# One transformer block: sparse attention, state-space branch and routed experts

A Trainium2 kernel in Tile, and a series of changes to it. Each change is traced through the code, then its result is given.

The kernel normalises 256 tokens, transposes them, and multiplies them by 37 of 53 weight chunks; the other 16 serve the branch and output projections. Each chunk is split into a high and a low part, and three matmul passes per k step are summed in PSUM. Generators interleave these chunks with top-64 sparse attention and with the state-space branch, whose gated outputs are merged, projected and added to the input. A router then picks two experts per token, and eight groups of four experts gather up to 32 tokens per expert, run gate, up and down matmuls, and accumulate in four PSUM tiles seeded with the residual. Expert weights are fetched ahead into tagged slots that earlier tiles release; tokens beyond 32 per expert take a conditional loop at the end. The scheduler derives the waits between engines from tile accesses, and where all slots of a tag are taken, a tile waits until an earlier tile of that tag has been released.

## The inputs

The reference program's inputs, by name, type and shape:

~~~text
x: float32 [1, 256, 1024]
attn_norm: float32 [1, 1024]
w_in: float32 [1, 1024, 9320]
q_norm: float32 [1, 64]
k_norm: float32 [1, 64]
idx_k_norm: float32 [1, 64]
conv_w: float32 [1, 4, 3072]
conv_b: float32 [1, 3072]
dt_bias: float32 [1, 32]
a_log: float32 [1, 32]
d_skip: float32 [1, 32]
ssd_norm: float32 [1, 2048]
w_attn_branch: float32 [1, 1024, 1024]
w_ssd_branch: float32 [1, 2048, 1024]
w_out: float32 [1, 1024, 1024]
ffn_norm: float32 [1, 1024]
w_route_group: float32 [1, 1024, 4]
b_route_group: float32 [1, 4]
w_route_expert: float32 [1, 1024, 32]
b_route_expert: float32 [1, 32]
w_gate: float32 [1, 4, 8, 1024, 256]
w_up: float32 [1, 4, 8, 1024, 256]
w_down: float32 [1, 4, 8, 256, 1024]
~~~

## The kernel

This version passes the check below.

~~~python
import math
from contextlib import ExitStack
import numpy as np
import concourse.bass as bass
import concourse.tile as tile
from concourse import mybir
from concourse.bass import ds
from concourse._compat import with_exitstack
F32 = mybir.dt.float32
F32R = mybir.dt.float32r
BF16 = mybir.dt.bfloat16
I32 = mybir.dt.int32
AF = mybir.ActivationFunctionType
ALU = mybir.AluOpType
AX = mybir.AxisListType
PSUM = bass.MemoryType.PSUM
P = 128
T = 256
D = 1024
KD = 8
HD = 64
EPS = 1e-6
NSLOT = 32
SENT = -3.3e38
NEGI = -3.0e38
RSQ = float(0x5F3759DF)
C_LAYOUT = {}
def _const_layout():
    off = 0
    for name, w in (
        ("cbm", 256), ("tri", 128), ("ii", 32), ("cos", 32), ("sin", 32),
        ("gio", 4), ("sio", 32),
        ("convw", 96), ("convb", 24), ("snorm", 16), ("dskip", 16),
        ("qn", 64), ("kn", 64), ("ikn", 64), ("dtb", 32), ("alog", 32), ("br", 36),
    ):
        C_LAYOUT[name] = (off, off + w)
        off += w
    return off
NCONST = _const_layout()
@with_exitstack
def block_kernel(ctx, tc, xin, idn, ngain, cpack, late, wsm, win, wbr, wgu, wdn, out, dbg=None):
    nc = tc.nc
    pe, act, dve, pool = nc.tensor, nc.scalar, nc.vector, nc.gpsimd
    cst = ctx.enter_context(tc.tile_pool(name="cst", bufs=1))
    big = ctx.enter_context(tc.tile_pool(name="big", bufs=1, side="right"))
    pmm = ctx.enter_context(tc.tile_pool(name="pmm", bufs=3, space=PSUM))
    t1 = ExitStack()
    paux = t1.enter_context(tc.tile_pool(name="paux", bufs=2, space=PSUM))
    def bigt(shape, dt, name, tag="L"):
        if tag == "X":
            return xp.tile(shape, dt, tag="X", name=name)
        return big.tile(shape, dt, tag=tag, bufs=NBUF[tag], name=name)
    def dump(name, ap):
        if dbg is not None and name in dbg:
            nc.sync.dma_start(dbg[name], ap)
    ident = cst.tile([P, P], F32, name="ident")
    act.dma_start(ident, idn)
    x_sb = bigt([P, 2, D], F32, "x_sb", "V")
    for t in range(2):
        nc.sync.dma_start(x_sb[:, t, :], xin[t * P:(t + 1) * P, :])
    n1 = ExitStack()
    n1p = n1.enter_context(tc.tile_pool(name="n1", bufs=1))
    ng = n1p.tile([P, D], F32, name="ng")
    act.dma_start(ng, ngain)
    cp = cst.tile([P, NCONST], F32, name="cp")
    def C(name):
        a, b = C_LAYOUT[name]
        return cp[:, a:b]
    def rsqrt(pl, v, n, tagp):
        i1 = pl.tile([P, n], I32, tag=tagp + "i", name=tagp + "i")
        y = pl.tile([P, n], F32, tag=tagp + "y", name=tagp + "y")
        a = pl.tile([P, n], F32, tag=tagp + "a", name=tagp + "a")
        dve.tensor_scalar(i1, v.bitcast(I32), 1, None, op0=ALU.arith_shift_right)
        dve.tensor_scalar(y.bitcast(I32), i1, -1.0, RSQ, op0=ALU.mult, op1=ALU.add)
        for _ in range(3):
            dve.tensor_mul(a, y, y)
            dve.scalar_tensor_tensor(a, a, -0.5, v, op0=ALU.mult, op1=ALU.mult)
            dve.scalar_tensor_tensor(y, a, 1.5, y, op0=ALU.add, op1=ALU.mult)
        return y
    hT = (bigt([P, KD, T], F32R, "hT_hi"), bigt([P, KD, T], F32R, "hT_lo"))
    hx = n1p.tile([P, 2, D], F32, name="hx")
    for t in range(2):
        ss = n1p.tile([P, 1], F32, name=f"ss{t}")
        act.activation(hx[:, t, :], x_sb[:, t, :], AF.Square, accum_out=ss)
        dve.tensor_scalar(ss, ss, 1.0 / D, EPS, op0=ALU.mult, op1=ALU.add)
        r = rsqrt(n1p, ss, 1, f"r{t}")
        dve.scalar_tensor_tensor(hx[:, t, :], x_sb[:, t, :], r, ng, op0=ALU.mult, op1=ALU.mult)
        for k4 in range(2):
            ps = paux.tile([P, 4, P], F32, tag="x", name="ps_h")
            ks = slice(4 * k4, 4 * k4 + 4)
            for kk in range(4):
                k = 4 * k4 + kk
                pe.transpose(ps[:, kk, :], hx[:, t, k * P:(k + 1) * P], ident)
            act.copy(hT[0][:, ks, t * P:(t + 1) * P], ps)
            dve.tensor_sub(hT[1][:, ks, t * P:(t + 1) * P], ps, hT[0][:, ks, t * P:(t + 1) * P].bitcast(F32))
    n1.close()
    act.dma_start(cp, cpack)
    def load_split(src, width, name, tags):
        raw = bigt([P, KD, width], F32, name + "_raw", tags[0])
        nc.sync.dma_start(raw, src)
        hl = []
        if tags[1] == "A":
            full = [bigt([P, KD, width], F32R, f"{name}_{x}", "A") for x in ("hi", "lo")]
        for i in range(2):
            ks = slice(4 * i, 4 * i + 4)
            if tags[1] == "A":
                hi, lo = (x[:, ks] for x in full)
            else:
                hi, lo = (bigt([P, 4, width], F32R, f"{name}_{x}", "S") for x in ("hi", "lo"))
            act.copy(hi, raw[:, ks])
            n = KSP[i]
            if n:
                dve.tensor_sub(lo[:, :n], raw[:, 4 * i:4 * i + n], hi[:, :n].bitcast(F32))
            if n < 4:
                pool.tensor_sub(lo[:, n:], raw[:, 4 * i + n:4 * i + 4], hi[:, n:].bitcast(F32))
            hl.append((hi, lo))
        return hl
    wsrc = [(wsm, P)] + [(win[i], 256) for i in range(36)] + [(wbr[i], 256) for i in range(16)]
    wready = []
    def next_w():
        i = len(wready)
        while len(wready) < min(len(wsrc), i + 1 + AHEAD) and len(wready) - used[0] < 1 + AHEAD:
            n = len(wready)
            tags = "RA" if n in (2, 5) else "RS"
            wready.append(load_split(wsrc[n][0], wsrc[n][1], f"w{n}", tags))
        used[0] += 1
        return wready[used[0] - 1]
    used = [0]
    PASSES = ((0, 0), (0, 1), (1, 0))
    def mm3(regions):
        for k in range(KD):
            for j, (ps, lhs, rhs) in enumerate(regions):
                for i, (a, b) in enumerate(PASSES):
                    pe.matmul(ps, lhsT=lhs[k][a], rhs=rhs[k][b],
                              start=j == 0 and k == 0 and i == 0,
                              stop=j == len(regions) - 1 and k == KD - 1 and i == 2)
    def pairs(tl, sl):
        return [(tl[0][:, k, sl], tl[1][:, k, sl]) for k in range(KD)]
    def wpairs(w, sl):
        return [(w[k // 4][0][:, k % 4, sl], w[k // 4][1][:, k % 4, sl]) for k in range(KD)]
    hT_all = pairs(hT, slice(0, T))
    ewt, etags = [], []
    def prefetch(tags):
        for tag in tags:
            n = len(ewt)
            if n == 96:
                return
            q, i = divmod(n, 12)
            src = wgu[q, i] if i < KD else wdn[q, i - KD]
            etags.append(tag)
            m = 2 if tag == "S" else 4
            v = []
            for e in range(0, 4, m):
                w = bigt([P, m, 512], F32, f"we{q}_{i}", tag)
                nc.sync.dma_start(w, src[:, e:e + m])
                v += [w[:, j, :] for j in range(m)]
            ewt.append(v)
    def tm_chunk(w, src, name):
        ps = pmm.tile([P, 2, T], F32, tag="mm", name="ps_" + name)
        mm3([(ps[:, t, :], pairs(src, slice(t * P, (t + 1) * P)), wpairs(w, slice(0, T))) for t in range(2)])
        return ps
    def cm_chunk(name, src=hT_all):
        w = next_w()
        ps = pmm.tile([P, 2, T], F32, tag="mm", name="ps_" + name)
        mm3([(ps[:, b, :], wpairs(w, slice(b * P, (b + 1) * P)), src) for b in range(2)])
        return ps
    ssd1 = t1.enter_context(tc.tile_pool(name="ssd1", bufs=1))
    cv = t1.enter_context(tc.tile_pool(name="cv", bufs=2))
    t2 = ExitStack()
    att = t2.enter_context(tc.tile_pool(name="att", bufs=2))
    att1 = t2.enter_context(tc.tile_pool(name="att1", bufs=1))
    cosb = C("cos").rearrange("p (t d) -> p t d", t=2)
    sinb = C("sin").rearrange("p (t d) -> p t d", t=2)
    def qk_chunk(ps, nh, gain, name):
        src = ps.rearrange("p t (h d) -> p t h d", d=HD)
        qn = att.tile([P, 2, 4, HD], F32, tag="qn", name="qn_" + name)[:, :, :nh, :]
        if gain is not None:
            sq = att.tile([P, 2, 4, HD], F32, tag="sm", bufs=3, name="sq_" + name)[:, :, :nh, :]
            act.activation(sq, src, AF.Square)
            ss = att.tile([P, 2, 4], F32, tag="ss", name="ss_" + name)[:, :, :nh]
            dve.tensor_reduce(ss, sq, axis=AX.X, op=ALU.add)
            v = att.tile([P, 8], F32, tag="sv", name="sv_" + name)[:, :2 * nh]
            dve.tensor_scalar(v, ss.rearrange("p t h -> p (t h)") if nh == 4 else ss[:, :, 0],
                              1.0 / HD, EPS, op0=ALU.mult, op1=ALU.add)
            r = rsqrt(att, v, 2 * nh, "qr" if nh == 4 else "ir")
            r4 = r.rearrange("p (t h) -> p t h", h=nh).unsqueeze(3)
            dve.tensor_tensor(qn, src, r4.to_broadcast([P, 2, nh, HD]), op=ALU.mult)
            dve.tensor_tensor(qn, qn, gain.unsqueeze(1).unsqueeze(1).to_broadcast([P, 2, nh, HD]), op=ALU.mult)
        else:
            act.copy(qn, src)
        c4 = cosb.unsqueeze(2).to_broadcast([P, 2, nh, 16])
        s4 = sinb.unsqueeze(2).to_broadcast([P, 2, nh, 16])
        rc = att.tile([P, 2, 4, 16], F32, tag="rc", name="rc_" + name)[:, :, :nh, :]
        rs = att.tile([P, 2, 4, 16], F32, tag="rs", name="rs_" + name)[:, :, :nh, :]
        pool.tensor_tensor(rc, qn[:, :, :, 0:16], c4, op=ALU.mult)
        pool.tensor_tensor(rs, qn[:, :, :, 0:16], s4, op=ALU.mult)
        pool.tensor_tensor(qn[:, :, :, 0:8], rc[:, :, :, 0:8], rs[:, :, :, 8:16], op=ALU.subtract)
        pool.tensor_tensor(qn[:, :, :, 8:16], rc[:, :, :, 8:16], rs[:, :, :, 0:8], op=ALU.add)
        return qn
    def split_stack(qn, nh, name):
        st = att.tile([P, 2, 4, 2, HD], F32R, tag="st", name="st_" + name)[:, :, :nh]
        act.copy(st[:, :, :, 0, :], qn)
        dve.tensor_sub(st[:, :, :, 1, :], qn, st[:, :, :, 0, :].bitcast(F32))
        return st
    def stack_T(dst, h0, st, nh, name):
        for t in range(2):
            ps = paux.tile([P, 4, P], F32, tag="x", name="psT_" + name)
            for h in range(nh):
                pe.transpose(ps[:, h, :], st[:, t, h].rearrange("p a d -> p (a d)").bitcast(F32), ident)
            o = dst[:, h0:h0 + nh, t * P:(t + 1) * P]
            if t == 0:
                act.copy(o, ps[:, :nh, :])
            else:
                dve.tensor_copy(o, ps[:, :nh, :])
    def key_chunk(dst_hi, dst_lo, qn, nh, name):
        sth = att.tile([P, 2, 4, 2, HD], F32R, tag="st", name="sth_" + name)[:, :, :nh]
        stl = att.tile([P, 2, 4, 2, HD], F32R, tag="st", name="stl_" + name)[:, :, :nh]
        for a in range(2):
            act.copy(sth[:, :, :, a, :], qn)
        for a in range(2):
            dve.tensor_sub(stl[:, :, :, a, :], qn, sth[:, :, :, 0, :].bitcast(F32))
        stack_T(dst_hi, 0, sth, nh, name + "h")
        stack_T(dst_lo, 0, stl, nh, name + "l")
    def interleave(chunks, side, per):
        done = 0
        for i, c in enumerate(chunks):
            c()
            while done < per * (i + 1):
                next(side, None)
                done += 1
        for _ in side:
            pass
    iws = att1.tile([P, 2, 8], F32, name="iws")
    dtx = ssd1.tile([P, 2, 32], F32, name="dtx")
    ikT = att1.tile([P, 2, T], F32R, name="ikT")
    iqT = bigt([P, 8, T], F32R, "iqT")
    v_sb = att1.tile([P, 2, 256], F32, name="v_sb")
    def first_chunk():
        w0 = next_w()
        ps = pmm.tile([P, T], F32, tag="mm", name="ps_c0")
        mm3([(ps, wpairs(w0, slice(0, P)), hT_all)])
        return ps
    def first_proc(ps):
        c0 = att.tile([P, T], F32, tag="PT0", name="c0")
        act.copy(c0, ps)
        ps0 = paux.tile([P, 2, P], F32, tag="x", name="ps0")
        for t in range(2):
            pe.transpose(ps0[:, t, :], c0[:, t * P:(t + 1) * P], ident)
        act.activation(iws, ps0[:, :, 64:72], AF.Copy, scale=8 ** -0.5)
        dve.tensor_tensor(dtx, ps0[:, :, 72:104], C("dtb").unsqueeze(1).to_broadcast([P, 2, 32]), op=ALU.add)
        ikn = qk_chunk(ps0[:, :, 0:64], 1, C("ikn"), "ik")
        key_chunk(ikT[:, 0:1, :], ikT[:, 1:2, :], ikn, 1, "ik")
    def iq_proc(ps, c):
        st = split_stack(qk_chunk(ps, 4, None, f"iq{c}"), 4, f"iq{c}")
        stack_T(iqT, 4 * c, st, 4, f"iq{c}")
    bias_t = []
    def index_proc(t):
        nk = P * (t + 1)
        sc = att1.tile([P, nk], F32, name=f"sc{t}")
        for hp in range(4):
            ps = paux.tile([P, 2, T], F32, tag="s", name="ps_i")
            for hh in range(2):
                h = 2 * hp + hh
                for i in range(2):
                    pe.matmul(ps[:, hh, :nk], lhsT=iqT[:, h, t * P:(t + 1) * P], rhs=ikT[:, i, :nk],
                              start=i == 0, stop=i == 1)
            rel = att.tile([P, 2, T], F32, tag="sm", bufs=3, name="rel")[:, :, :nk]
            act.activation(rel, ps[:, :, :nk], AF.Relu, scale=0.125)
            for hh in range(2):
                h = 2 * hp + hh
                if h == 0:
                    dve.tensor_scalar(sc, rel[:, 0, :], iws[:, t, 0:1], None, op0=ALU.mult)
                else:
                    dve.scalar_tensor_tensor(sc, rel[:, hh, :], iws[:, t, h:h + 1], sc, op0=ALU.mult, op1=ALU.add)
            yield
        dve.memset(sc[0:64, nk - 64:nk], NEGI)
        dump(f"sc{t}", sc)
        for r in range(8):
            m8 = att.tile([P, 8], F32, tag="m8", name="m8")
            dve.max(m8, sc)
            dve.match_replace(sc, m8, sc, SENT)
            if r == 3:
                yield
        dve.tensor_scalar(sc, sc, 0.5 * (SENT + NEGI), -1e30, op0=ALU.is_gt, op1=ALU.mult)
        bias_t.append(sc)
        yield
    kT = []
    qT = []
    def k_proc(ps):
        kT.append(bigt([P, 2, 4, T], F32R, "kT"))
        key_chunk(kT[0][:, 0], kT[0][:, 1], qk_chunk(ps, 4, C("kn"), "k"), 4, "k")
    def v_proc(ps):
        act.copy(v_sb, ps)
    def q_proc(ps, c):
        if c % 2 == 0:
            qT.append(bigt([P, 8, T], F32R, f"qT{c // 2}"))
        st = split_stack(qk_chunk(ps, 4, C("qn"), f"q{c}"), 4, f"q{c}")
        stack_T(qT[c // 2], 4 * (c % 2), st, 4, f"q{c}")
    def tm(name):
        return tm_chunk(next_w(), hT, name)
    ta = bigt([P, KD, T], F32, "ta", "G")
    tb = bigt([P, KD, T], F32, "tb", "G")
    def gate(n, c):
        tg = ta if n == "a" else tb
        ps = cm_chunk(f"g{n}{c}")
        act.activation(tg[:, 2 * c:2 * c + 2, :], ps, AF.Tanh, scale=0.5)
    p_c0 = first_chunk()
    p_iq0 = tm("iq0")
    first_proc(p_c0)
    p_iq1 = tm("iq1")
    iq_proc(p_iq0, 0)
    p_k = tm("k")
    iq_proc(p_iq1, 1)
    p_v = tm("v")
    v_proc(p_v)
    k_proc(p_k)
    p_q = tm("q0")
    for c in range(1, 4):
        p_n = tm(f"q{c}")
        q_proc(p_q, c - 1)
        p_q = p_n
    gate("a", 0)
    q_proc(p_q, 3)
    aT = (bigt([P, 8, T], F32R, "aT_hi", "A"), bigt([P, 8, T], F32R, "aT_lo", "A"))
    def attention(t, jp):
        nk = P * (t + 1)
        PTs = []
        for jj in range(2):
            j = 2 * jp + jj
            PT = [att.tile([P, 4, P], F32, tag=f"PT{kt}", name=f"PT{kt}") for kt in range(t + 1)]
            PTs.append(PT)
            for g2 in range(2):
                ps = paux.tile([P, 2, T], F32, tag="s", name="ps_s")
                for gg in range(2):
                    h = 4 * j + 2 * g2 + gg
                    q = qT[h // 8][:, h % 8, t * P:(t + 1) * P]
                    for i in range(2):
                        pe.matmul(ps[:, gg, :nk], lhsT=q, rhs=kT[0][:, i, j, :nk], start=i == 0, stop=i == 1)
                sm = att.tile([P, 2, T], F32, tag="sm", bufs=3, name="sm")[:, :, :nk]
                mx = att.tile([P, 2], F32, tag="mx", name="mx")
                for gg in range(2):
                    dve.tensor_tensor_reduce(out=sm[:, gg, :], in0=ps[:, gg, :nk], in1=bias_t[t], scale=1.0,
                                             scalar=SENT, op0=ALU.add, op1=ALU.max, accum_out=mx[:, gg:gg + 1])
                dve.tensor_scalar(mx, mx, -0.125, None, op0=ALU.mult)
                su = att.tile([P, 2], F32, tag="su", name="su")
                for gg in range(2):
                    act.activation(sm[:, gg, :], sm[:, gg, :], AF.Exp, scale=0.125, bias=mx[:, gg:gg + 1],
                                   accum_out=su[:, gg:gg + 1])
                dve.reciprocal(su, su)
                pool.tensor_tensor(sm, sm, su.unsqueeze(2).to_broadcast([P, 2, nk]), op=ALU.mult)
                pt = paux.tile([P, 2, 2, P], F32, tag="x", name="pt")
                for kt in range(t + 1):
                    for gg in range(2):
                        pe.transpose(pt[:, kt, gg, :], sm[:, gg, kt * P:(kt + 1) * P], ident)
                for kt in range(t + 1):
                    act.copy(PT[kt][:, 2 * g2:2 * g2 + 2, :], pt[:, kt])
                yield
        po = paux.tile([P, 4, P], F32, tag="x", name="po")
        for kt in range(t + 1):
            for jj in range(2):
                j = 2 * jp + jj
                pe.matmul(po[64 * jj:64 * jj + 64], lhsT=v_sb[:, kt, j * HD:(j + 1) * HD], rhs=PTs[jj][kt],
                          start=kt == 0, stop=kt == t)
        o = slice(4 * jp, 4 * jp + 4)
        tok = slice(t * P, (t + 1) * P)
        act.copy(aT[0][:, o, tok], po)
        dve.tensor_sub(aT[1][:, o, tok], po, aT[0][:, o, tok].bitcast(F32))
    def attention_all():
        for t in range(2):
            yield from index_proc(t)
        for t in range(2):
            for jp in range(2):
                yield from attention(t, jp)
    convw, convb = C("convw"), C("convb")
    def conv_silu2(ps, ct, dst):
        acc = cv.tile([P, T], F32, tag="acc", name="acc")
        w = convw[:, 4 * ct:4 * ct + 4]
        act.activation(acc, ps, AF.Identity, scale=w[:, 3:4], bias=convb[:, ct:ct + 1])
        for j in range(1, 4):
            dve.scalar_tensor_tensor(acc[:, j:], ps[:, :T - j], w[:, 3 - j:4 - j], acc[:, j:],
                                     op0=ALU.mult, op1=ALU.add)
        th = cv.tile([P, T], F32, tag="th", name="th")
        act.activation(th, acc, AF.Tanh, scale=0.5)
        dve.scalar_tensor_tensor(dst, th, 1.0, acc, op0=ALU.add, op1=ALU.mult)
    bc = bigt([P, 8, T], F32, "bc")
    def bc_chunk(c):
        ps = cm_chunk(f"bc{c}")
        for b in range(2):
            conv_silu2(ps[:, b, :], 2 * c + b, bc[:, 2 * c + b, :])
    interleave([(lambda n=n, c=c: gate(n, c)) for n, c in
                (("a", 1), ("a", 2), ("a", 3), ("b", 0), ("b", 1), ("b", 2), ("b", 3))]
               + [(lambda c=c: bc_chunk(c)) for c in range(4)], attention_all(), ATT_PER)
    dump("aT_hi", aT[0].bitcast(F32))
    dump("aT_lo", aT[1].bitcast(F32))
    t2.close()
    ssd = t1.enter_context(tc.tile_pool(name="ssd", bufs=2, reuse_waits="tile"))
    ab = ssd1.tile([P, 2, 32], F32, name="ab")
    ex = ssd1.tile([P, 2, 32], F32, name="ex")
    u1 = ssd1.tile([P, 2, 32], F32, name="u1")
    lg = ssd1.tile([P, 2, 32], F32, name="lg")
    dth = ssd1.tile([P, 2, 32], F32, name="dth")
    ea = ssd1.tile([P, 32], F32, name="ea")
    da = ssd1.tile([P, 2, 32], F32, name="da")
    ones = ssd1.tile([P, P], F32, name="ones")
    nacs = ssd1.tile([P, 2, 32], F32, name="nacs")
    ahl = ssd1.tile([P, 2, P], F32R, name="ahl")
    acsT = ssd1.tile([P, T], F32R, name="acsT")
    cb0 = ssd1.tile([P, 4, T], F32, name="cb0")
    cb1 = ssd1.tile([P, 4, P], F32, name="cb1")
    iir = ssd1.tile([P, 32], F32R, name="iir")
    hsk = ssd1.tile([P, 16], F32, name="hsk")
    def ssd_prep():
        act.activation(ab, dtx, AF.Abs)
        act.activation(ex, ab, AF.Exp, scale=-1.0)
        dve.tensor_scalar(u1, ex, 1.0, None, op0=ALU.add)
        act.activation(lg, u1, AF.Ln)
        dve.scalar_tensor_tensor(ab, u1, -1.0, ex, op0=ALU.add, op1=ALU.subtract)
        dve.reciprocal(u1, u1)
        dve.tensor_mul(ab, ab, u1)
        dve.tensor_sub(lg, lg, ab)
        dve.scalar_tensor_tensor(lg, dtx, 0.0, lg, op0=ALU.max, op1=ALU.add)
        dve.tensor_scalar(dth, lg, 0.5, None, op0=ALU.mult)
        act.activation(ea, C("alog"), AF.Exp)
        dve.scalar_tensor_tensor(da, lg, -1.0, ea.unsqueeze(1).to_broadcast([P, 2, 32]), op0=ALU.mult, op1=ALU.mult)
        pool.memset(ones, 1.0)
        ps_c = paux.tile([P, 2, 32], F32, tag="x", name="ps_c")
        pe.matmul(ps_c[:, 0, :], lhsT=C("tri"), rhs=da[:, 0, :], start=True, stop=True)
        pe.matmul(ps_c[:, 1, :], lhsT=ones, rhs=da[:, 0, :], start=True, stop=False)
        pe.matmul(ps_c[:, 1, :], lhsT=C("tri"), rhs=da[:, 1, :], start=False, stop=True)
        act.activation(nacs, ps_c, AF.Copy, scale=-1.0)
        yield
        dve.tensor_scalar(ahl, ident.unsqueeze(1).to_broadcast([P, 2, P]), 0.0, None, op0=ALU.mult)
        act.copy(ahl[:, :, 0:32], ps_c)
        dve.tensor_sub(ahl[:, :, 32:64], ps_c, ahl[:, :, 0:32].bitcast(F32))
        ps_a = paux.tile([P, T], F32, tag="x", name="ps_a")
        for t in range(2):
            pe.transpose(ps_a[:, t * P:(t + 1) * P], ahl[:, t, :].bitcast(F32), ident)
        act.copy(acsT, ps_a)
        yield
        cbm = C("cbm")
        for g in range(4):
            ps = paux.tile([P, 384], F32, tag="x", name="ps_cb")
            pe.matmul(ps[:, 0:256], lhsT=bc[:, g, 0:P], rhs=bc[:, 4 + g, :], start=True, stop=True)
            pe.matmul(ps[:, 256:384], lhsT=bc[:, g, P:T], rhs=bc[:, 4 + g, P:T], start=True, stop=True)
            dve.tensor_tensor(cb0[:, g, :], ps[:, 0:256], cbm, op=ALU.mult)
            dve.tensor_tensor(cb1[:, g, :], ps[:, 256:384], cbm[:, 0:P], op=ALU.mult)
            yield
        dve.tensor_copy(iir, C("ii"))
        dve.tensor_scalar(hsk, C("dskip"), 0.5, None, op0=ALU.mult)
    snorm = C("snorm")
    yT = [(bigt([P, 8, T], F32R, f"yT{i}_hi"), bigt([P, 8, T], F32R, f"yT{i}_lo")) for i in range(2)]
    xs_t, zs_t = {}, {}
    def xs_chunk(g, c):
        if c == 0:
            xs_t[g] = cv.tile([P, 4, T], F32, tag="xs", name=f"xs{g}")
        ps = cm_chunk(f"xs{g}{c}")
        for b in range(2):
            conv_silu2(ps[:, b, :], 8 + 4 * g + 2 * c + b, xs_t[g][:, 2 * c + b, :])
    def z_chunk(g, c):
        if c == 0:
            zs_t[g] = cv.tile([P, 4, T], F32, tag="zs", name=f"zs{g}", bufs=1)
        ps = cm_chunk(f"z{g}{c}")
        for b in range(2):
            th = cv.tile([P, T], F32, tag="th", name="zth")
            act.activation(th, ps[:, b, :], AF.Tanh, scale=0.5)
            dve.scalar_tensor_tensor(zs_t[g][:, 2 * c + b, :], th, 1.0, ps[:, b, :], op0=ALU.add, op1=ALU.mult)
    def group_chunks(g):
        return [(lambda c=c: xs_chunk(g, c)) for c in range(2)] + [(lambda c=c: z_chunk(g, c)) for c in range(2)]
    def ssd_group(g):
        xs, zs = xs_t[g], zs_t[g]
        xdt = ssd.tile([P, 2, 8, HD], F32, tag="xdt", name=f"xdt{g}", bufs=1)
        for t in range(2):
            ps = paux.tile([P, 8, HD], F32, tag="x", name="ps_x")
            for b in range(4):
                pe.transpose(ps[:, 2 * b:2 * b + 2, :].rearrange("p h d -> p (h d)"),
                             xs[:, b, t * P:(t + 1) * P], ident)
            dve.tensor_tensor(xdt[:, t], ps,
                              dth[:, t, 8 * g:8 * g + 8].unsqueeze(2).to_broadcast([P, 8, HD]), op=ALU.mult)
        yield
        yg = ssd.tile([P, 4, T], F32, tag="yg", name=f"yg{g}", bufs=1)
        ps_n = paux.tile([P, 2], F32, tag="n", bufs=1, name="ps_n")
        for q in range(2):
            e01 = ssd.tile([P, 4, T + P], F32, tag="e0", name="e01")
            e0, e1 = e01[:, :, :T], e01[:, :, T:]
            for h2 in range(2):
                ps = paux.tile([P, 2, T], F32, tag="s", name="ps_b")
                for hh in range(2):
                    h = 8 * g + 4 * q + 2 * h2 + hh
                    hq = 2 * h2 + hh
                    pe.matmul(ps[:, hh, :], lhsT=iir[:, h:h + 1].to_broadcast([P, P]), rhs=acsT,
                              start=True, stop=True)
                    act.activation(e0[:, hq, :], ps[:, hh, :], AF.Abs, bias=nacs[:, 0, h:h + 1])
                    act.activation(e1[:, hq, :], ps[:, hh, P:T], AF.Abs, bias=nacs[:, 1, h:h + 1])
            act.activation(e01, e01, AF.Exp, scale=-1.0)
            dve.tensor_tensor(e0, e0, cb0[:, g, :].unsqueeze(1).to_broadcast([P, 4, T]), op=ALU.mult)
            pool.tensor_tensor(e1, e1, cb1[:, g, :].unsqueeze(1).to_broadcast([P, 4, P]), op=ALU.mult)
            yield
            for h2 in range(2):
                py = paux.tile([P, T], F32, tag="x", name="py")
                for hh in range(2):
                    hq = 2 * h2 + hh
                    o = py[64 * hh:64 * hh + 64]
                    pe.matmul(o, lhsT=xdt[:, 0, 4 * q + hq, :], rhs=e0[:, hq, :], start=True, stop=False)
                for hh in range(2):
                    hq = 2 * h2 + hh
                    o = py[64 * hh:64 * hh + 64]
                    pe.matmul(o[:, P:T], lhsT=xdt[:, 1, 4 * q + hq, :], rhs=e1[:, hq, :], start=False, stop=True)
                b = 2 * q + h2
                ct = 4 * g + b
                dve.scalar_tensor_tensor(yg[:, b, :], xs[:, b, :], hsk[:, ct:ct + 1], py, op0=ALU.mult, op1=ALU.add)
                dve.tensor_tensor(yg[:, b, :], yg[:, b, :], zs[:, b, :], op=ALU.mult)
                sq = ssd.tile([P, T], F32, tag="ysq", name="ysq")
                act.activation(sq, yg[:, b, :], AF.Square)
                for t in range(2):
                    pe.matmul(ps_n[:, t:t + 1], lhsT=sq[:, t * P:(t + 1) * P], rhs=ones[:, 0:1],
                              start=b == 0 and t == 0, stop=b == 3 and t == 1)
            yield
        v = ssd.tile([P, 2], F32, tag="nv", name="nv")
        dve.tensor_scalar(v, ps_n, 0.25 / 512, EPS, op0=ALU.mult, op1=ALU.add)
        r = rsqrt(ssd, v, 2, "nr")
        dve.tensor_scalar(r, r, 0.5, None, op0=ALU.mult)
        ps_r = paux.tile([P, T], F32, tag="x", name="ps_r")
        for t in range(2):
            pe.matmul(ps_r[:, t * P:(t + 1) * P], lhsT=r[:, t:t + 1].to_broadcast([P, P]), rhs=ident,
                      start=True, stop=True)
        for b in range(4):
            ct = 4 * g + b
            dve.scalar_tensor_tensor(yg[:, b, :], yg[:, b, :], snorm[:, ct:ct + 1], ps_r, op0=ALU.mult, op1=ALU.mult)
        hi, lo = yT[g // 2]
        o = slice(4 * (g % 2), 4 * (g % 2) + 4)
        act.copy(hi[:, o, :], yg)
        dve.tensor_sub(lo[:, o, :], yg, hi[:, o, :].bitcast(F32))
    aT_all = pairs(aT, slice(0, T))
    def wa_chunk(c):
        ps = cm_chunk("A", aT_all)
        o = slice(2 * c, 2 * c + 2)
        dve.scalar_tensor_tensor(ta[:, o, :], ta[:, o, :], 1.0, ps, op0=ALU.add, op1=ALU.mult)
    interleave(group_chunks(0), ssd_prep(), 1.5)
    for g in range(3):
        interleave(group_chunks(g + 1), ssd_group(g), SSD_PER)
    prefetch("LL")
    interleave([(lambda c=c: wa_chunk(c)) for c in range(4)], ssd_group(3), SSD_PER)
    prefetch("AA")
    for i in range(2):
        dump(f"yT{i}_hi", yT[i][0].bitcast(F32))
        dump(f"yT{i}_lo", yT[i][1].bitcast(F32))
    t1.close()
    mo = ctx.enter_context(tc.tile_pool(name="mo", bufs=1, reuse_waits="tile"))
    mo2 = ctx.enter_context(tc.tile_pool(name="mo2", bufs=2, reuse_waits="tile"))
    xp = ctx.enter_context(tc.tile_pool(name="xp", bufs=NX, reuse_waits="tile"))
    pacc = ctx.enter_context(tc.tile_pool(name="pacc", bufs=1, space=PSUM, reuse_waits="tile"))
    lt = bigt([P, D + 288], F32, "lt", "X")
    act.dma_start(lt, late)
    prefetch("X" * (NX - 1))
    yTs = [pairs(yT[i], slice(0, T)) for i in range(2)]
    mT = None
    for i in range(2):
        if i:
            mT = (bigt([P, KD, T], F32R, "mT_hi"), bigt([P, KD, T], F32R, "mT_lo"))
        for c in range(4):
            ps = cm_chunk("S", yTs[i])
            o = slice(2 * c, 2 * c + 2)
            m = mo2.tile([P, 2, T], F32, tag="y", name="mg")
            dve.scalar_tensor_tensor(m, tb[:, o, :], 1.0, ps, op0=ALU.add, op1=ALU.mult)
            if i == 0:
                pool.tensor_add(ta[:, o, :], m, ta[:, o, :])
            else:
                dve.tensor_add(m, m, ta[:, o, :])
                act.copy(mT[0][:, o, :], m)
                dve.tensor_sub(mT[1][:, o, :], m, mT[0][:, o, :].bitcast(F32))
    prefetch("LLGG")
    fgain = lt[:, 0:D]
    wr = lt[:, D:D + 288].rearrange("p (k n) -> p k n", n=36)
    x1 = x_sb
    xg1 = mo.tile([P, 2, D], F32, name="xg1")
    trs = mo.tile([P, P], BF16, name="trs")
    dve.tensor_sub(trs, C("tri"), ident)
    on16 = mo.tile([P, P], BF16, name="on16")
    pool.memset(on16, 1.0)
    ssq = mo.tile([P, 2, 4], F32, name="ssq")
    ps_lg = pacc.tile([P, 2, 36], F32, tag="acc00", name="ps_lg")
    for c in range(4):
        ps = tm_chunk(next_w(), mT, "o")
        o = slice(256 * c, 256 * c + 256)
        dve.scalar_tensor_tensor(x1[:, :, o], ps, 0.5, x_sb[:, :, o], op0=ALU.mult, op1=ALU.add)
        dve.tensor_tensor(xg1[:, :, o], x1[:, :, o], fgain[:, o].unsqueeze(1).to_broadcast([P, 2, 256]), op=ALU.mult)
        for t in range(2):
            sq = mo2.tile([P, 256], F32, tag="th", name="sqo")
            act.activation(sq, x1[:, t, o], AF.Square, accum_out=ssq[:, t, c:c + 1])
        ps = pacc.tile([P, 2, T], F32, tag="acc01", name="ps_hf")
        for kk in range(2):
            for t in range(2):
                k = 2 * c + kk
                pe.transpose(ps[:, kk, t * P:(t + 1) * P], xg1[:, t, k * P:(k + 1) * P], ident)
        xT = mo2.tile([P, 2, T], F32, tag="y", name="xT")
        act.copy(xT, ps)
        for kk in range(2):
            for t in range(2):
                k = 2 * c + kk
                pe.matmul(ps_lg[:, t, :], lhsT=xT[:, kk, t * P:(t + 1) * P], rhs=wr[:, k, :],
                          start=k == 0 and t == 0, stop=k == KD - 1 and t == 1)
    dump("x1", x1)
    prefetch("R" * NBUF["R"] + "S" * (NBUF["S"] // 2) + "LLX")
    ms = mo.tile([P, 2], F32, name="ms")
    dve.tensor_reduce(ms, ssq, axis=AX.X, op=ALU.add)
    dve.tensor_scalar(ms, ms, 1.0 / D, EPS, op0=ALU.mult, op1=ALU.add)
    r = rsqrt(mo, ms, 2, "fr")
    logit = mo.tile([P, 2, 36], F32, name="logit")
    for t in range(2):
        dve.scalar_tensor_tensor(logit[:, t, :], ps_lg[:, t, :], r[:, t:t + 1], C("br"), op0=ALU.mult, op1=ALU.add)
    dump("logit", logit)
    acc = [[pacc.tile([P, 512], F32, tag=f"acc{t}{n}", name=f"acc{t}{n}") for n in range(2)] for t in range(2)]
    for t in range(2):
        for n in (1, 0):
            pe.matmul(acc[t][n], lhsT=ident, rhs=x1[:, t, 512 * n:512 * n + 512], start=True, stop=False)
    prefetch("V")
    G, E = logit[:, :, 0:4], logit[:, :, 4:36]
    hf = xg1
    for t in range(2):
        act.activation(hf[:, t, :], xg1[:, t, :], AF.Copy, scale=r[:, t:t + 1])
    def bc3(ap, n):
        return ap.unsqueeze(2).to_broadcast([P, 2, n])
    gm = mo.tile([P, 2], F32, name="gm")
    dve.tensor_reduce(gm, G, axis=AX.X, op=ALU.max)
    gv = mo.tile([P, 2, 4], F32, name="gv")
    for t in range(2):
        dve.scalar_tensor_tensor(gv[:, t, :], G[:, t, :], gm[:, t:t + 1], C("gio"), op0=ALU.is_equal, op1=ALU.mult)
    gf = mo.tile([P, 2], F32, name="gf")
    dve.tensor_reduce(gf, gv, axis=AX.X, op=ALU.max)
    for t in range(2):
        dve.tensor_scalar(gv[:, t, :], gv[:, t, :], gf[:, t:t + 1], -1e30, op0=ALU.is_lt, op1=ALU.mult)
    em = mo.tile([P, 2, 32], F32, name="em")
    dve.tensor_tensor(em.rearrange("p t (g e) -> p t g e", g=4), E.rearrange("p t (g e) -> p t g e", g=4),
                      gv.unsqueeze(3).to_broadcast([P, 2, 4, 8]), op=ALU.add)
    m8 = mo.tile([P, 2, 8], F32, name="rm8")
    em2 = mo.tile([P, 2, 32], F32, name="em2")
    v12 = mo.tile([P, 2, 2], F32, name="v12")
    for t in range(2):
        dve.max(m8[:, t, :], em[:, t, :])
    dve.tensor_copy(v12, m8[:, :, 0:2])
    dve.memset(m8[:, :, 2:8], -SENT)
    for t in range(2):
        dve.match_replace(em2[:, t, :], m8[:, t, :], em[:, t, :], SENT)
    sel = mo.tile([P, 2, 32], BF16, name="sel")
    dve.tensor_tensor(sel, em2, em, op=ALU.not_equal)
    ps_rk = pmm.tile([P, 2, 32], F32, tag="mm", name="ps_rk")
    pe.matmul(ps_rk[:, 0, :], lhsT=trs, rhs=sel[:, 0, :], start=True, stop=True)
    pe.matmul(ps_rk[:, 1, :], lhsT=on16, rhs=sel[:, 0, :], start=True, stop=False)
    pe.matmul(ps_rk[:, 1, :], lhsT=trs, rhs=sel[:, 1, :], start=False, stop=True)
    rk = mo.tile([P, 2, 32], F32, name="rk")
    dve.scalar_tensor_tensor(rk, ps_rk, 1.0, sel, op0=ALU.add, op1=ALU.mult)
    sio = C("sio")
    def slots_of(q):
        Dm = mo2.tile([P, 2, 4, NSLOT], F32, tag="Dm", name="Dm")
        for t in range(2):
            dve.tensor_tensor(Dm[:, t], rk[:, t, 4 * q:4 * q + 4].unsqueeze(2).to_broadcast([P, 4, NSLOT]),
                              sio.unsqueeze(1).to_broadcast([P, 4, NSLOT]), op=ALU.is_equal)
        return Dm
    ge = mo.tile([P, 2, 4], F32, name="ge")
    gs = mo.tile([P, 2], F32, name="gs")
    cmb = mo.tile([P, 2, 32], F32, name="cmb")
    pd = mo.tile([P, 2], F32, name="pd")
    dve.tensor_tensor(ge, G, bc3(gm, 4), op=ALU.subtract)
    act.activation(ge, ge, AF.Exp)
    dve.tensor_reduce(gs, ge, axis=AX.X, op=ALU.add)
    dve.tensor_tensor(cmb, em, bc3(v12[:, :, 0], 32), op=ALU.subtract)
    act.activation(cmb, cmb, AF.Exp)
    dve.tensor_sub(pd, v12[:, :, 1], v12[:, :, 0])
    act.activation(pd, pd, AF.Exp)
    dve.scalar_tensor_tensor(pd, pd, 1.0, gs, op0=ALU.add, op1=ALU.mult)
    dve.reciprocal(pd, pd)
    dve.tensor_tensor(cmb, cmb, sel, op=ALU.mult)
    dve.tensor_tensor(cmb, cmb, bc3(pd, 32), op=ALU.mult)
    dump("cmb", cmb)
    cov = mo.tile([P, 2, 32], F32, name="cov")
    cov2 = mo.tile([P, 2, 28], F32, name="cov2")
    dve.scalar_tensor_tensor(cov, rk, float(CAP), cmb, op0=ALU.is_gt, op1=ALU.mult)
    mr = mo.tile([P, 1], F32, name="mr")
    dve.tensor_reduce(mr, rk, axis=AX.XY, op=ALU.max)
    ps_mr = pmm.tile([1, P], F32, tag="mm", name="ps_mr")
    pe.transpose(ps_mr, mr, ident)
    mi = mo.tile([1, 1], I32, name="mi")
    dve.tensor_reduce(mi, ps_mr, axis=AX.X, op=ALU.max)
    def pt_(shape, name):
        return pmm.tile(shape, F32, tag="mm", name=name)
    ring = list(etags)
    for q in range(8):
        while len(ewt) < 12 * (q + 1):
            prefetch(ring[len(ewt) % len(ring)])
        wg, wd = ewt[12 * q:12 * q + KD], ewt[12 * q + KD:12 * q + 12]
        es = slice(4 * q, 4 * q + 4)
        Dm = slots_of(q)
        xg = mo2.tile([P, KD, P], F32, tag="xg", bufs=1, name="xg")
        for k4 in range(2):
            ps = pt_([P, 4, P], "ps_g")
            for kk in range(4):
                k = 4 * k4 + kk
                for t in range(2):
                    pe.matmul(ps[:, kk, :], lhsT=hf[:, t, k * P:(k + 1) * P],
                              rhs=Dm[:, t].rearrange("p e j -> p (e j)"), start=t == 0, stop=t == 1)
            if k4:
                act.copy(xg[:, 4 * k4:4 * k4 + 4, :], ps)
            else:
                dve.tensor_copy(xg[:, 4 * k4:4 * k4 + 4, :], ps)
        dc = mo2.tile([P, 2, 4, NSLOT], F32, tag="dc", name="dc")
        for t in range(2):
            pool.tensor_tensor(dc[:, t], Dm[:, t],
                               cmb[:, t, es].unsqueeze(2).to_broadcast([P, 4, NSLOT]), op=ALU.mult)
        ps = pt_([P, T], "ps_dt")
        for t in range(2):
            pe.transpose(ps[:, t * P:(t + 1) * P], dc[:, t].rearrange("p e j -> p (e j)"), ident)
        dcT = mo2.tile([P, T], F32, tag="dcT", name="dcT")
        act.copy(dcT, ps)
        pgu = pacc.tile([P, 512], F32, tag="pgu", name="pgu")
        for k in range(KD):
            for e in range(4):
                pe.matmul(pgu[32 * e:32 * e + 32, :], lhsT=xg[:, k, 32 * e:32 * e + 32], rhs=wg[k][e],
                          start=k == 0, stop=k == KD - 1, tile_position=(0, 32 * e))
        th = mo2.tile([P, 256], F32, tag="th", name="th")
        act.activation(th, pgu[:, 0:256], AF.Tanh, scale=0.5)
        ac = mo2.tile([P, 256], F32, tag="ac", bufs=1, name="ac")
        dve.scalar_tensor_tensor(ac, th, 1.0, pgu[:, 0:256], op0=ALU.add, op1=ALU.mult)
        dve.scalar_tensor_tensor(ac, pgu[:, 256:512], 0.5, ac, op0=ALU.mult, op1=ALU.mult)
        ps = pt_([P, 2, P], "ps_at")
        for i in range(2):
            pe.transpose(ps[:, i, :], ac[:, i * P:(i + 1) * P], ident)
        aTt = mo2.tile([P, 2, P], F32, tag="aTt", bufs=1, name="aTt")
        dve.tensor_copy(aTt, ps)
        for n in range(2):
            y = mo2.tile([P, 512], F32, tag="y", name="y")
            py = pt_([P, 512], "py")
            for f in range(2):
                for e in range(4):
                    pe.matmul(py[32 * e:32 * e + 32, :], lhsT=aTt[:, f, 32 * e:32 * e + 32],
                              rhs=wd[2 * n + f][e], start=f == 0, stop=f == 1, tile_position=(0, 32 * e))
            if n:
                act.copy(y, py)
            else:
                dve.tensor_copy(y, py)
            for t in range(2):
                pe.matmul(acc[t][n], lhsT=dcT[:, t * P:(t + 1) * P], rhs=y, start=False, stop=q == 7)
    xo = bigt([P, 2, D], F32, "xo")
    for n in range(2):
        for t in range(2):
            o = slice(512 * n, 512 * n + 512)
            if t:
                dve.tensor_copy(xo[:, t, o], acc[t][n])
            else:
                act.copy(xo[:, t, o], acc[t][n])
            (nc.sync if t else act).dma_start(out[t * P:(t + 1) * P, o], xo[:, t, o])
    most = nc.values_load(mi, min_val=0, max_val=T)
    with tc.If(most > CAP):
        hfT = bigt([P, KD, T], F32, "hfT")
        for k2 in range(4):
            ps = pt_([P, 2, T], "ps_ht")
            for kk in range(2):
                for t in range(2):
                    k = 2 * k2 + kk
                    pe.transpose(ps[:, kk, t * P:(t + 1) * P], hf[:, t, k * P:(k + 1) * P], ident)
            act.copy(hfT[:, 2 * k2:2 * k2 + 2, :], ps)
        with tc.For_i(0, 8, 1) as qi:
            for e in range(4):
                w = [bigt([P, 4, 512], F32, f"og{e}_{k4}") for k4 in range(2)]
                for k4 in range(2):
                    nc.sync.dma_start(w[k4], wgu[ds(qi, 1), 4 * k4:4 * k4 + 4, :, e, :].rearrange("o k p n -> p (o k) n"))
                w2 = bigt([P, 4, 512], F32, f"od{e}")
                nc.sync.dma_start(w2, wdn[ds(qi, 1), :, :, e, :].rearrange("o i p n -> p (o i) n"))
                ah = mo2.tile([P, 2, T], F32, tag="xg", bufs=1, name="oah")
                for f in range(2):
                    pg = pt_([P, 2, T], "opg")
                    for i in range(2):
                        for k in range(KD):
                            pe.matmul(pg[:, i, :], lhsT=w[k // 4][:, k % 4, 256 * i + P * f:256 * i + P * f + P],
                                      rhs=hfT[:, k, :], start=k == 0, stop=k == KD - 1)
                    th = mo2.tile([P, T], F32, tag="th", name="oth")
                    act.activation(th, pg[:, 0, :], AF.Tanh, scale=0.5)
                    dve.scalar_tensor_tensor(ah[:, f, :], th, 1.0, pg[:, 0, :], op0=ALU.add, op1=ALU.mult)
                    dve.scalar_tensor_tensor(ah[:, f, :], pg[:, 1, :], 0.5, ah[:, f, :], op0=ALU.mult, op1=ALU.mult)
                for n in range(2):
                    o = slice(512 * n, 512 * n + 512)
                    for t in range(2):
                        py = pt_([P, 512], "opy")
                        for f in range(2):
                            pe.matmul(py, lhsT=ah[:, f, t * P:(t + 1) * P], rhs=w2[:, 2 * n + f, :],
                                      start=f == 0, stop=f == 1)
                        dve.scalar_tensor_tensor(xo[:, t, o], py, cov[:, t, e:e + 1], xo[:, t, o],
                                                 op0=ALU.mult, op1=ALU.add)
            dve.tensor_copy(cov2, cov[:, :, 4:32])
            dve.tensor_copy(cov[:, :, 0:28], cov2)
        for t in range(2):
            nc.sync.dma_start(out[t * P:(t + 1) * P, :], xo[:, t, :])
CAP = NSLOT
KSP = (4, 2)
AHEAD = 1
NX = 4
ATT_PER = 2
SSD_PER = 1.6
NBUF = {"R": 2, "S": 8, "A": 2, "G": 2, "L": 6, "V": 1}
SPLITS = (1024, 256, 256, 512, 64, 8, 2048, 3072, 32, 1024, 1024)
def _kmajor(w, cols):
    return np.ascontiguousarray(w.reshape(-1, P, w.shape[1]).transpose(1, 0, 2)[:, :, cols])
def _bcast(v):
    return np.broadcast_to(np.asarray(v).reshape(1, -1), (P, np.asarray(v).size))
def _cols(v):
    return np.asarray(v).reshape(-1, P).T
def prep(inp):
    f = np.float32
    inp = {k: np.asarray(v) for k, v in inp.items()}
    off = dict(zip(("q", "k", "v", "iq", "ik", "iw", "z", "xbc", "dt", "ga", "gb"),
                   np.concatenate([[0], np.cumsum(SPLITS)[:-1]])))
    w_in = inp["w_in"][0]
    def rng(name, a, n):
        return np.arange(off[name] + a, off[name] + a + n)
    wsm = _kmajor(w_in, np.concatenate([rng("ik", 0, 64), rng("iw", 0, 8), rng("dt", 0, 32)]))
    wsm = np.pad(wsm, ((0, 0), (0, 0), (0, P - wsm.shape[2])))
    order = [rng("iq", 0, 256), rng("iq", 256, 256), rng("k", 0, 256), rng("v", 0, 256)]
    order += [rng("q", 256 * i, 256) for i in range(4)]
    order += [rng("ga", 256 * c, 256) for c in range(4)] + [rng("gb", 256 * c, 256) for c in range(4)]
    order += [rng("xbc", 2048 + 256 * i, 256) for i in range(4)]
    for g in range(4):
        order += [rng("xbc", 512 * g, 256), rng("xbc", 512 * g + 256, 256)]
        order += [rng("z", 512 * g, 256), rng("z", 512 * g + 256, 256)]
    wk = w_in.reshape(KD, P, -1).transpose(1, 0, 2)
    win = np.stack([wk[:, :, o] for o in order])
    wa = inp["w_attn_branch"][0].reshape(2, 2, 4, HD, D).transpose(1, 3, 0, 2, 4).reshape(P, 8, D)
    ws = inp["w_ssd_branch"][0].reshape(16, P, D).transpose(1, 0, 2)
    wo = inp["w_out"][0].reshape(8, P, D).transpose(1, 0, 2)
    cut = [slice(256 * c, 256 * c + 256) for c in range(4)]
    wbr = [wa[:, :, o] for o in cut]
    wbr += [ws[:, 8 * i:8 * i + 8, o] for i in range(2) for o in cut]
    wbr = np.stack(wbr + [wo[:, :, o] for o in cut])
    wg = inp["w_gate"][0].reshape(8, 4, KD, P, 256)
    wu = inp["w_up"][0].reshape(8, 4, KD, P, 256)
    wgu = np.concatenate([wg, wu], axis=-1).transpose(0, 2, 3, 1, 4)
    wdn = inp["w_down"][0].reshape(8, 4, 2, P, 2, 512).transpose(0, 4, 2, 3, 1, 5).reshape(8, 4, P, 4, 512)
    half = 8
    inv = (500000.0 ** (-np.arange(half, dtype=f) * f(2.0) / f(16))).astype(f)
    ang = np.arange(T, dtype=f)[:, None] * inv[None, :]
    c16 = np.concatenate([np.cos(ang), np.cos(ang)], 1).astype(f).reshape(2, P, 16).transpose(1, 0, 2).reshape(P, 32)
    s16 = np.concatenate([np.sin(ang), np.sin(ang)], 1).astype(f).reshape(2, P, 16).transpose(1, 0, 2).reshape(P, 32)
    tri = (np.arange(P)[:, None] <= np.arange(P)[None, :]).astype(f)
    ii = np.zeros((P, 32), f)
    ii[np.arange(64), np.arange(64) % 32] = 1.0
    xo = np.concatenate([np.arange(2048, 3072), np.arange(2048)])
    cw = inp["conv_w"][0][:, xo]
    parts = {
        "cbm": np.concatenate([f(0.25) * tri, np.full((P, P), 0.25, f)], 1),
        "tri": tri,
        "ii": ii,
        "cos": c16, "sin": s16,
        "gio": _bcast(np.arange(4, 0, -1).astype(f)),
        "sio": _bcast(np.where(np.arange(1, 33) <= CAP, np.arange(1, 33), -1).astype(f)),
        "convw": cw.reshape(4, 24, P).transpose(2, 1, 0).reshape(P, 96),
        "convb": _cols(inp["conv_b"][0][xo]),
        "snorm": _cols(inp["ssd_norm"][0]),
        "dskip": np.repeat(inp["d_skip"][0].reshape(16, 2, 1), 64, axis=2).reshape(16, P).T,
        "qn": _bcast(inp["q_norm"][0]), "kn": _bcast(inp["k_norm"][0]), "ikn": _bcast(inp["idx_k_norm"][0]),
        "dtb": _bcast(inp["dt_bias"][0]), "alog": _bcast(inp["a_log"][0]),
        "br": _bcast(np.concatenate([inp["b_route_group"][0], inp["b_route_expert"][0]])),
    }
    cpack = np.concatenate([parts[n] for n in C_LAYOUT], axis=1)
    wr = np.concatenate([inp["w_route_group"][0], inp["w_route_expert"][0]], axis=1)
    late = np.concatenate([_bcast(inp["ffn_norm"][0]), wr.reshape(KD, P, 36).transpose(1, 0, 2).reshape(P, 288)], axis=1)
    arrs = {"xin": inp["x"][0], "idn": np.eye(P, dtype=f), "ngain": _bcast(inp["attn_norm"][0]), "cpack": cpack, "late": late, "wsm": wsm, "win": win, "wbr": wbr,
            "wgu": wgu, "wdn": wdn}
    return {k: np.ascontiguousarray(v) for k, v in arrs.items()}
def kernel(**inputs):
    import concourse.bacc as _bacc
    from concourse.bass_utils import run_bass_kernel_spmd as _run
    arrays = prep(inputs)
    nc = _bacc.Bacc("TRN2", target_bir_lowering=False, num_devices=1)
    args = [nc.dram_tensor(n, a.shape, mybir.dt.from_np(a.dtype), kind="ExternalInput").ap()
            for n, a in arrays.items()]
    o = nc.dram_tensor("out", (T, D), F32, kind="ExternalOutput").ap()
    with tile.TileContext(nc, schedule_with_timeline_sim=True) as tc:
        block_kernel(tc, *args, o)
    r = _run(nc, [arrays], core_ids=[0])
    return r.results[0]["out"].reshape(1, T, D)
~~~

## The check

Each version is built for the chip and then run in the instruction-level simulator with its race detector on. The run must end, and the outputs must be finite and agree with the reference within bounds. A version can fail by a data race (a PSUM bank conflict among them), a semaphore race, a deadlock, NaN or inf, wrong values, a read of memory that it has not written, or a refusal by the build. The simulator fills memory that was never written with NaN and refuses most reads of bytes that still belong to an earlier tile. Tile gives a tile its slot at its first write; tiles of one tag take their slots in the order in which the code first writes them, while other ready work may be reordered; a deadlock over slots is found when the kernel is built.

## Change 1, to the kernel above

~~~diff
--- before.py
+++ after.py
@@ -55,7 +55,7 @@
             nc.sync.dma_start(dbg[name], ap)
     ident = cst.tile([P, P], F32, name="ident")
     act.dma_start(ident, idn)
-    x_sb = bigt([P, 2, D], F32, "x_sb", "V")
+    x_sb = cst.tile([P, 2, D], F32, name="x_sb")
     for t in range(2):
         nc.sync.dma_start(x_sb[:, t, :], xin[t * P:(t + 1) * P, :])
     n1 = ExitStack()
@@ -121,7 +121,7 @@
         i = len(wready)
         while len(wready) < min(len(wsrc), i + 1 + AHEAD) and len(wready) - used[0] < 1 + AHEAD:
             n = len(wready)
-            tags = "RA" if n in (2, 5) else "RS"
+            tags = "RA" if n in (2, 5) else "XS" if n >= len(wsrc) - 8 and n % 2 else "RS"
             wready.append(load_split(wsrc[n][0], wsrc[n][1], f"w{n}", tags))
         used[0] += 1
         return wready[used[0] - 1]
~~~

The change allocates `x_sb` in the pool `cst` instead of under tag `V`, and gives the raw tiles of four of the last eight weight chunks tag `X` instead of `R`. Two things are to be checked: whether the SBUF has room for `x_sb` in `cst` beside the slot of tag `V`, and whether each such raw tile gets a slot of `X` without waiting on work that needs it.

With `NBUF`, `big` takes per partition 16 KiB for `R`, 32 for `S`, 16 each for `A` and `G`, 48 for `L`, and 8 for `V`, which `prefetch("V")` still uses: 136. `cst` holds `ident`, `cp` and now `x_sb`: 0.5 + 3.75 + 8 = 12.25. With `ssd1` at 10.8125, `cv` at 16 and `att` at 28.6875, 203.75 KiB are taken. The Trainium skill, in "SBUF — State Buffer", gives about 208 usable. `att1` needs 5.5625: `iws` 0.0625, `ikT` and `v_sb` 2 each, `sc0` 0.5, `sc1` 1. It does not fit.

The chunks with tag `X` are 45, 47, 49 and 51. `xp` has four slots, already filled by `lt` and `prefetch("X" * (NX - 1))`. The projection loop reads `lt` and the experts read the other three; both come after `mT`, which needs chunk 45. That is a circle over slots.

This second fault belongs to scheduling, done when the context closes. The pools are placed while `block_kernel` is traced, so the lack of room for `att1` is met first.

Verdict: the build refuses it.

Result: the version was refused by the build.

~~~text
ValueError: Not enough space for pool "att1" with 5.5625 kb per partition, max_allocated=0 in MemoryType.SB. There was 4.09375 kb per partition left
  Pool allocated at kernel.py:171
  line 876, in kernel: block_kernel(tc, *args, o)
~~~

## Change 2, to the kernel above

~~~diff
--- before.py
+++ after.py
@@ -601,6 +601,11 @@
                           start=k == 0 and t == 0, stop=k == KD - 1 and t == 1)
     dump("x1", x1)
     prefetch("R" * NBUF["R"] + "S" * (NBUF["S"] // 2) + "LLX")
+    acc = [[pacc.tile([P, 512], F32, tag=f"acc{t}{n}", name=f"acc{t}{n}") for n in range(2)] for t in range(2)]
+    for t in range(2):
+        for n in (1, 0):
+            pe.matmul(acc[t][n], lhsT=ident, rhs=x1[:, t, 512 * n:512 * n + 512], start=True, stop=False)
+    prefetch("V")
     ms = mo.tile([P, 2], F32, name="ms")
     dve.tensor_reduce(ms, ssq, axis=AX.X, op=ALU.add)
     dve.tensor_scalar(ms, ms, 1.0 / D, EPS, op0=ALU.mult, op1=ALU.add)
@@ -609,11 +614,6 @@
     for t in range(2):
         dve.scalar_tensor_tensor(logit[:, t, :], ps_lg[:, t, :], r[:, t:t + 1], C("br"), op0=ALU.mult, op1=ALU.add)
     dump("logit", logit)
-    acc = [[pacc.tile([P, 512], F32, tag=f"acc{t}{n}", name=f"acc{t}{n}") for n in range(2)] for t in range(2)]
-    for t in range(2):
-        for n in (1, 0):
-            pe.matmul(acc[t][n], lhsT=ident, rhs=x1[:, t, 512 * n:512 * n + 512], start=True, stop=False)
-    prefetch("V")
     G, E = logit[:, :, 0:4], logit[:, :, 4:36]
     hf = xg1
     for t in range(2):
@@ -827,7 +827,8 @@
     wo = inp["w_out"][0].reshape(8, P, D).transpose(1, 0, 2)
     cut = [slice(256 * c, 256 * c + 256) for c in range(4)]
     wbr = [wa[:, :, o] for o in cut]
-    wbr += [ws[:, 8 * i:8 * i + 8, o] for i in range(2) for o in cut]
+    for o in cut:
+        wbr += [ws[:, 0:8, o], ws[:, 8:16, o]]
     wbr = np.stack(wbr + [wo[:, :, o] for o in cut])
     wg = inp["w_gate"][0].reshape(8, 4, KD, P, 256)
     wu = inp["w_up"][0].reshape(8, 4, KD, P, 256)
~~~

The change moves the allocation and first matmuls of `acc`, with `prefetch("V")`, ahead of the computation of `logit`, and reorders the `ws` slices in `wbr`. Two things are to be checked: whether `ps_lg` is read into `logit` before `acc[0][0]` takes the slot of tag `acc00`, and whether the order of `wbr` matches the order in which the `next_w` calls consume it.

`ps_lg` and `acc[0][0]` share tag `acc00` of `pacc`, which has `bufs=1`. The release of `ps_lg` depends on all its accessors, the two `logit` instructions included, wherever they stand in the code. The seed matmul of `acc[0][0]` therefore waits for them. They need only `ps_lg`, `r` and `C("br")`, and `r` comes from `ssq` through DVE work alone, so nothing behind the waiting matmul holds them up. `logit` reads intact sums.

The consumer of the `ws` chunks is `for i in range(2)` around `for c in range(4)`, each step multiplying `next_w()` with `yTs[i]`. At position p it expects rows of half p // 4 and columns of cut p % 4. The new `for o in cut` supplies half p % 2 and cut p // 2. These agree only at p = 0 and p = 7. At p = 1, for example, half 0 of `yT` with output columns of cut 1 is multiplied by `ws[:, 8:16, o]` of cut 0.

All shapes are equal, so six of the eight products enter `ta` and `mT` wrong, and the output with them.

Verdict: it gives wrong values.

Result: the version gave wrong values.

~~~text
output 0 (1, 256, 1024): relative error 1.333e+00 (under 2e-2 is asked for); farthest at (0, 129, 102): -23.139741897583008 for 44.53553771972656
~~~

## Change 3, to the kernel above

~~~diff
--- before.py
+++ after.py
@@ -783,12 +783,12 @@
                         for f in range(2):
                             pe.matmul(py, lhsT=ah[:, f, t * P:(t + 1) * P], rhs=w2[:, 2 * n + f, :],
                                       start=f == 0, stop=f == 1)
-                        dve.scalar_tensor_tensor(xo[:, t, o], py, cov[:, t, e:e + 1], xo[:, t, o],
+                        dve.scalar_tensor_tensor(x1[:, t, o], py, cov[:, t, e:e + 1], x1[:, t, o],
                                                  op0=ALU.mult, op1=ALU.add)
             dve.tensor_copy(cov2, cov[:, :, 4:32])
             dve.tensor_copy(cov[:, :, 0:28], cov2)
         for t in range(2):
-            nc.sync.dma_start(out[t * P:(t + 1) * P, :], xo[:, t, :])
+            nc.sync.dma_start(out[t * P:(t + 1) * P, :], x1[:, t, :])
 CAP = NSLOT
 KSP = (4, 2)
 AHEAD = 1
~~~

The change makes the overflow path under `tc.If(most > CAP)` accumulate into `x1` and store `x1` to `out`, where it used `xo` before. Two things are to be checked: whether `x1` holds, on entry to that path, the sum to which the overflow terms must be added, and whether the lifetime of `x_sb` is compatible with the expert weights that `prefetch("V")` places in its slot.

`x1 = x_sb`, and the projection loop leaves in it the input plus half of `ps`, the residual alone. The expert terms go into `acc[t][n]`, seeded from `x1`, and only `xo` receives the finished `acc`. On entry `x1` thus lacks the expert sum, and for `most > CAP` the last stores would drop it. That is an error of values at run time; the fault at the second place is met earlier, in the build.

Tag `V` has one slot, which `x_sb` keeps until its last access, now under `tc.If`. `prefetch("V")` follows 2 + 2 + 3 + 4 + 9 others, so it makes entry 20 of `ewt`: `wd[0]` of `q` = 1, waiting for that slot. Without it the first `py` of `q` = 1 is never written, and later tiles of its tag `mm` are first written after it, so `acc` is never finished and `xo` is never written. `hfT` has tag `L` like `xo` and is first written after it. The new uses of `x1` need `py`, hence `ah`, `pg` and `hfT`. So `x_sb` is never released, and the circle is closed.

Verdict: it deadlocks.

Result: the version deadlocked.

~~~text
DeadlockException: Deadlock detected!
Tile we1_8_5168 (needed by I-5169, InstDMACopy from kernel.py::155) is waiting for a slot of tag 'V' of pool 'big' (bufs=1); all of that tag's slots are held by x_sb_69.
Tile we3_8_5581 (needed by I-5582, InstDMACopy from kernel.py::155) is waiting for a slot of tag 'A' of pool 'big' (bufs=2); all of that tag's slots are held by we1_11_5329, we2_0_5432.
Tile we4_3_5696 (needed by I-5697, InstDMACopy from kernel.py::155) is waiting for a slot of tag 'G' of pool 'big' (bufs=2); all of that tag's slots are held by we2_6_5444, we2_7_5446.
Tile Dm_5722 (needed by I-5723, InstTensorTensor from kernel.py::656) is waiting for a slot of tag 'Dm' (without tag= or offset=, a tile's tag is its name) of pool 'mo2' (bufs=2); all of that tag's slots are held by Dm_5460, Dm_5589.
[cut]
~~~

## Change 4, to the kernel above

~~~diff
--- before.py
+++ after.py
@@ -601,6 +601,11 @@
                           start=k == 0 and t == 0, stop=k == KD - 1 and t == 1)
     dump("x1", x1)
     prefetch("R" * NBUF["R"] + "S" * (NBUF["S"] // 2) + "LLX")
+    acc = [[pacc.tile([P, 512], F32, tag=f"acc{t}{n}", name=f"acc{t}{n}") for n in range(2)] for t in range(2)]
+    for t in range(2):
+        for n in (1, 0):
+            pe.matmul(acc[t][n], lhsT=ident, rhs=x1[:, t, 512 * n:512 * n + 512], start=True, stop=False)
+    prefetch("V")
     ms = mo.tile([P, 2], F32, name="ms")
     dve.tensor_reduce(ms, ssq, axis=AX.X, op=ALU.add)
     dve.tensor_scalar(ms, ms, 1.0 / D, EPS, op0=ALU.mult, op1=ALU.add)
@@ -609,11 +614,6 @@
     for t in range(2):
         dve.scalar_tensor_tensor(logit[:, t, :], ps_lg[:, t, :], r[:, t:t + 1], C("br"), op0=ALU.mult, op1=ALU.add)
     dump("logit", logit)
-    acc = [[pacc.tile([P, 512], F32, tag=f"acc{t}{n}", name=f"acc{t}{n}") for n in range(2)] for t in range(2)]
-    for t in range(2):
-        for n in (1, 0):
-            pe.matmul(acc[t][n], lhsT=ident, rhs=x1[:, t, 512 * n:512 * n + 512], start=True, stop=False)
-    prefetch("V")
     G, E = logit[:, :, 0:4], logit[:, :, 4:36]
     hf = xg1
     for t in range(2):
@@ -792,7 +792,7 @@
 CAP = NSLOT
 KSP = (4, 2)
 AHEAD = 1
-NX = 4
+NX = 3
 ATT_PER = 2
 SSD_PER = 1.6
 NBUF = {"R": 2, "S": 8, "A": 2, "G": 2, "L": 6, "V": 1}
~~~

The change moves the allocation and first matmuls of `acc`, with `prefetch("V")`, ahead of the computation of `logit`, and lowers `NX` from 4 to 3. Two things are to be checked: whether `acc[0][0]` can wait for the last read of `ps_lg` without blocking that read, and whether every tile that `prefetch` takes through the shorter `ring` finds a slot freed by an earlier user.

`ps_lg` holds the one slot of tag `acc00`, and its release depends on all its accessors, the two `logit` instructions included although they now stand later. The seed of `acc[0][0]` waits for them on PE. They run on DVE from `ps_lg`, `C("br")` and `r`, which DVE derives from `ssq`; none of these needs a later matmul or a later weight. The DMA of `prefetch("V")` waits for the seeds to read `x1`, and `logit` does not wait for that DMA. The wait has no circle, and `logit` reads intact sums.

With `NX = 3`, `lt` and two weights fill `xp`. The `X` of `"LLX"` takes the slot of `lt`, whose last readers are in the projection loop before it. `ring` has 20 entries: six `L`, two `A`, three `X`, two `G`, two `R`, four `S` of two tiles each, one `V`. These counts equal the slots of each tag, so weight n takes the slot of weight n − 20. A group uses 12 weights, so weight n − 20 belongs to an earlier group, whose matmuls do not need weight n. Every slot comes free.

Verdict: it passes the check.

Result: the version passed the check.
